# A change to a kernel

A Trainium2 kernel in Tile. Each change is traced through the code before it is run; then its result is given, and at the end why.

## The inputs

From the reference program:

~~~python
D_MODEL = 1024
BATCH = 1
SEQ = 512
DEPTH = 1
N_META = 16
ATT_HEADS = 4
ATT_HEAD_DIM = 64
ATT_V_DIM = 2 * ATT_HEAD_DIM
REC_HEADS = 4
REC_DK = 128
REC_DV = 128
ATT_WIDTH = ATT_HEADS * ATT_V_DIM
REC_WIDTH = REC_HEADS * REC_DV
MIX_WIDTH = ATT_WIDTH + REC_WIDTH
COL_SIZES = (
    ATT_HEADS * 2 * ATT_HEAD_DIM,
    ATT_HEADS * 2 * ATT_HEAD_DIM,
    ATT_WIDTH,
    REC_HEADS * REC_DK,
    REC_HEADS * REC_DK,
    REC_WIDTH,
    REC_WIDTH,
)
IN_COLS = sum(COL_SIZES)
SPLIT_POINTS = tuple(int(v) for v in np.cumsum(COL_SIZES)[:-1])
Q_BLOCK = 128
REC_CHUNK = 64
ROPE_THETA = 10000.0
PEER_HEADS = 8
PEER_QUERY_DIM = 256
N_KEYS = 128
N_EXPERTS = N_KEYS * N_KEYS
PEER_TOPK = 16
PEER_BLOCK = 128
EPS = 1e-6
DEPTH_2 = 4
N_MIXERS = 3
EXPAND = 2
D_INNER = EXPAND * D_MODEL
POOL_WINDOWS = (2, 4, 8, 16)
N_POOL_GROUPS = len(POOL_WINDOWS)
POOL_GROUP = D_INNER // N_POOL_GROUPS
CONV_WIDTH = 3
N_HEADS = 16
QK_NOPE_DIM = 128
QK_ROPE_DIM = 64
Q_LORA_RANK = 384
def setup_inputs(seed=0):
    out = dict(first_inputs(seed))
    for name, value in second_inputs(seed + 1).items():
        if name != "x":
            out[name + "_2"] = value
    return out
def setup_inputs(seed=0):
    import zlib
    import numpy as np
    out = dict(_drawn_inputs(seed))
    spreads = {}
    factors = {'diff_lambda_k2': 4.173,
     'pool_norm_2': 2.777,
     'pool_scale_2': 3.941,
     'conv_norm_2': 2.79,
     'mla_norm_2': 8.0,
     'mla_q_norm_2': 8.0,
     'mla_kv_norm_2': 8.0,
     'final_norm_2': 2.795}
    for name, (base, spread) in spreads.items():
        noise = np.random.default_rng([zlib.crc32(name.encode()), seed]).standard_normal(out[name].shape)
        drawn = base * np.exp(spread * noise) if base else spread * noise
        out[name] = __import__('jax').numpy.asarray(drawn.astype(out[name].dtype))
    for name, factor in factors.items():
        out[name] = (out[name] * factor).astype(out[name].dtype)
    return out
~~~

## The kernel

This version passes the check below. Parts that the changes do not touch are left out, as marked.

~~~python
import math
from contextlib import ExitStack
import numpy as np
import concourse.bass as bass
import concourse.tile as tile
from concourse import mybir
from concourse._compat import with_exitstack
F32 = mybir.dt.float32
F32R = mybir.dt.float32r
F16 = mybir.dt.float16
U32 = mybir.dt.uint32
U16 = mybir.dt.uint16
I32 = mybir.dt.int32
AF = mybir.ActivationFunctionType
OP = mybir.AluOpType
AX = mybir.AxisListType
PSUM = bass.MemoryType.PSUM
DRAM = bass.MemoryType.DRAM
NM = 16
S = 512
T = NM + S
D = 1024
KT = D // 128
H1 = 4
HD = 64
NH2 = 16
EPS = 1e-6
LAM_INIT = 0.8 - 0.6 * math.exp(-0.3 * 0)
ATT_SCALE2 = (128 + 64) ** -0.5
NEG = -1e30
GSCALE = 2.0 ** 14
MAGIC = 12582912.0
SHIFT = 18.0
FILL = 1.8
SIDE = 3.5
WINDOWS = (2, 4, 8, 16)
# ... lines 37 to 42 left out
CST_COLS = _n
# ... lines 44 to 50 left out
VEC_COLS = _n
SEGS = []
# ... lines 53 to 56 left out
NCAND = _o + 8
@with_exitstack
def tile_model(ctx: ExitStack, tc: tile.TileContext, xT, cst, vec, pos, w_in, w_tok, w_out, w_q, subk,
# ... lines 60 to 63 left out
    cp = ctx.enter_context(tc.tile_pool(name="cp", bufs=1))
    hp = ctx.enter_context(tc.tile_pool(name="hp", bufs=1))
    wp = ctx.enter_context(tc.tile_pool(name="wp", bufs=4))
    xp = ctx.enter_context(tc.tile_pool(name="xp", bufs=KT))
    np_ = ctx.enter_context(tc.tile_pool(name="np", bufs=1))
    pm = ctx.enter_context(tc.tile_pool(name="pm", bufs=8, space=PSUM))
    cs = cp.tile([128, CST_COLS - 2 * T - 8 * 128], F32, name="cs")
    vc = cp.tile([128, VEC_COLS], F32, name="vc")
    c0 = _c["perm"][0]
    def ccol(name):
        o, w = _c[name]
        if o > _c["lev"][0]:
            o -= 8 * 128
        return cs[:, o - c0:o - c0 + w]
    def vcol(name, i=0, n=1):
        o, w = _v[name]
        return vc[:, o + i:o + i + n]
    H = hp.tile([128, KT, T], F32, name="H")
# ... lines 82 to 88 left out
    ident = cp.tile([128, 128], F32, name="ident")
# ... lines 90 to 92 left out
    ones = cp.tile([128, 128], F32, name="ones")
    gpsimd.memset(ones, 1.0)
    mhalf = cp.tile([128, 64], F32, name="mhalf")
    gpsimd.memset(mhalf, -0.5)
    def ptile():
        return pm.tile([128, 512], F32, name="mm")
    def load_w(src, n=1024, pool=None, bufs=None):
        pool = pool or wp
        raw = wp.tile([128, 1024], F32, name="wraw", bufs=3)
        sync.dma_start(raw[:, :n], src)
        hi = pool.tile([128, 1024], F32R, name="whi", bufs=bufs)
        scalar.copy(hi[:, :n], raw[:, :n])
        lo = pool.tile([128, 1024], F32R, name="wlo", bufs=bufs)
        vector.tensor_sub(lo[:, :n], raw[:, :n], hi[:, :n].bitcast(F32))
        return hi, lo
    def mm3(ps, sh, sl, mh, ml, start, stop):
        tensor.matmul(ps, sh, mh, start=start, stop=False)
        tensor.matmul(ps, sh, ml, start=False, stop=False)
        tensor.matmul(ps, sl, mh, start=False, stop=stop)
    def mm_steps(ps, w, off, x, stride=128):
        hi, lo = w
        us = 3 * x[0][0].shape[1] / 2400.0
        for k, (xh, xl) in enumerate(x):
            o = off + k * stride
            mm3(ps, hi[:, o:o + 128], lo[:, o:o + 128], xh, xl, k == 0, k == len(x) - 1)
            yield us
    def mm_tile(*args, **kw):
        for _ in mm_steps(*args, **kw):
            pass
    def rstd(ss, n, scale):
        p = ss.shape[0]
        t = np_.tile([128, 32], F32, name="rs_t", bufs=2)
        vector.tensor_scalar(t[:p, :n], ss, scale, EPS, op0=OP.mult, op1=OP.add)
        r = np_.tile([128, 32], F32, name="rs_r", bufs=3)
        gpsimd.tensor_tensor(r[:p, :n], t[:p, :n], mhalf[:p, :n], op=OP.pow)
        return r
    def bcast_cols(ps, r, c, n=4, off=0):
        for t in range(n):
            tensor.matmul(ps[:, off + t * 128:off + (t + 1) * 128],
                          r[:, c + t:c + t + 1].to_broadcast([128, 128]), ident, start=True, stop=True)
    def sumsq(tiles):
        acc = None
        n = tiles[0].shape[1]
        for t in tiles:
            sq = np_.tile([128, T], F32, name="sq", bufs=2)
# ... lines 138 to 140 left out
            else:
                a2 = np_.tile([128, T], F32, name="acc", bufs=2)
# ... lines 143 to 145 left out
    def norm_r(tiles, width):
        acc = sumsq(tiles)
        ss = ptile()
        for t in range(4):
            tensor.matmul(ss[:, t:t + 1], acc[:, t * 128:(t + 1) * 128], ones[:, 0:1], start=True, stop=True)
        r = rstd(ss[:, 0:4], 4, 1.0 / width)
        pb = ptile()
        bcast_cols(pb, r, 0)
        rb = np_.tile([128, T], F32, name="rb", bufs=2)
        scalar.copy(rb[:, :512], pb)
        return r, rb[:, :512]
    def split(x32, n=512, tagp="x", pool=None, bufs=None):
        pool = pool or xp
        hi = pool.tile([128, T if tagp == "x" else n], F32R, name=tagp + "h", bufs=bufs)
        lo = pool.tile([128, T if tagp == "x" else n], F32R, name=tagp + "l", bufs=bufs)
        scalar.copy(hi[:, :n], x32)
        vector.tensor_sub(lo[:, :n], x32, hi[:, :n].bitcast(F32))
        return hi[:, :n], lo[:, :n]
    def split_scaled(src, wc, n=512):
        hi = xp.tile([128, T], F32R, name="xh")
        lo = xp.tile([128, T], F32R, name="xl")
        scalar.activation(hi[:, :n], src, AF.Copy, scale=wc)
        vector.scalar_tensor_tensor(lo[:, :n], src, wc, hi[:, :n].bitcast(F32), op0=OP.mult, op1=OP.subtract)
        return hi[:, :n], lo[:, :n]
    def out_steps(wsrc, parts):
        for dp in range(4):
            w = load_w(wsrc[dp])
            for e in range(2):
                ps = ptile()
                yield from mm_steps(ps, w, e * 512, parts)
                vector.tensor_tensor(h[2 * dp + e], h[2 * dp + e], ps, op=OP.add)
    def accumulate_out(wsrc, parts):
        for _ in out_steps(wsrc, parts):
            pass
    def finish(tiles):
        for t in range(KT):
            sync.dma_start(out[t], tiles[t])
    def token_mix():
        with tc.tile_pool(name="b1", bufs=1, reuse_waits="tile") as bp:
            def at(name="a"):
                return bp.tile([128, T], F32, name="a", bufs=20)
            cossin = bp.tile([128, 2 * T], F32, name="cossin")
            sync.dma_start(cossin, cst[:, 0:2 * T])
            levf = bp.tile([128, 8 * 128], F32, name="AT", bufs=2)
            sync.dma_start(levf, cst[:, l0:l0 + 8 * 128])
            cos, sin = cossin[:, :T], cossin[:, T:]
            lev = bp.tile([128, 8, 128], U16, name="lev")
            vector.tensor_copy(lev, levf.rearrange("p (a b) -> p a b", a=8))
            def small_exp(x, n):
                e = bp.tile([128, 16], F32, name="se", bufs=2)
                scalar.activation(e[:, :n], x, AF.Sigmoid)
                scalar.activation(e[:, 8:8 + n], x, AF.Sigmoid, scale=-1.0)
                vector.reciprocal(e[:, 8:8 + n], e[:, 8:8 + n])
                vector.tensor_tensor(x, e[:, :n], e[:, 8:8 + n], op=OP.mult)
            sm = bp.tile([128, 40], F32, name="sm")
# ... lines 201 to 228 left out
            rt = bp.tile([128, 16], F32, name="rt")
            gpsimd.memset(rt, 0.0)
            vector.tensor_scalar(rt[:NM, 5:6], ss[:NM, 0:1], 1.0 / D, EPS, op0=OP.mult, op1=OP.add)
            vector.tensor_scalar(rt[:, 6:10], ss[:, 1:5], 1.0 / D, EPS, op0=OP.mult, op1=OP.add)
            gpsimd.tensor_tensor(rt[:NM, 0:1], rt[:NM, 5:6], mhalf[:NM, 0:1], op=OP.pow)
            gpsimd.tensor_tensor(rt[:, 1:5], rt[:, 6:10], mhalf[:, 0:4], op=OP.pow)
            rq8 = bp.tile([128, 4], F32, name="rq8")
            vector.tensor_scalar(rq8, rt[:, 1:5], HD ** -0.5, None, op0=OP.mult)
            rq8n = bp.tile([128, 4], F32, name="rq8n")
            vector.tensor_scalar(rq8n, rt[:, 1:5], -(HD ** -0.5), None, op0=OP.mult)
            rb = bp.tile([128, T], F32, name="rb1")
            pb = ptile()
            tensor.matmul(pb[:, 0:NM], rt[:, 0:1].to_broadcast([128, 128]), ident[:, 0:NM], start=True, stop=True)
            scalar.copy(rb[:, 0:NM], pb[:, 0:NM])
            pb = ptile()
            bcast_cols(pb, rt, 1)
            scalar.copy(rb[:, NM:], pb)
            def proj_real(c, x=xs):
                w = load_w(w_in[c])
                ps = ptile()
                mm_tile(ps, w, 0, [(a[:, NM:], b[:, NM:]) for a, b in xs])
                return ps
            def proj_all(c):
                w = load_w(w_in[c])
                res = []
                for s in range(2):
                    ps = ptile()
                    sl = slice(264 * s, 264 * (s + 1))
                    mm_tile(ps[:, :264], w, 0, [(a[:, sl], b[:, sl]) for a, b in xs])
                    res.append((ps[:, :264], sl))
                return res
            def proj_tok(i):
                v = bp.tile([128, 5, 512], F32, name="vt", bufs=2)
                ws = [load_w(w_tok[i, k2]) for k2 in range(4)]
                for t in range(5):
                    ps = ptile()
                    m = NM if t == 0 else 128
                    sl = slice(0, NM) if t == 0 else slice(NM + (t - 1) * 128, NM + t * 128)
                    for kt in range(KT):
                        hi, lo = ws[kt // 2]
                        wsl = slice((kt % 2) * 512, (kt % 2) * 512 + 512)
                        mm3(ps[:m], xs[kt][0][:, sl], xs[kt][1][:, sl], hi[:, wsl], lo[:, wsl],
                            kt == 0, kt == KT - 1)
                    scalar.activation(v[:m, t], ps[:m], AF.Copy, scale=rt[:m, t:t + 1])
                return v
            def rec_proj(hd):
                kf, f, q = at(), at(), at()
                for ps, sl in proj_all(16 + hd):
                    vector.tensor_tensor(f[:, sl], ps, rb[:, sl], op=OP.mult)
                scalar.activation(f, f, AF.Sigmoid)
                vector.tensor_scalar(f, f, omlb[:, hd:hd + 1], lb[:, hd:hd + 1], op0=OP.mult, op1=OP.add)
                vector.tensor_scalar(kf, f, -1.0, 1.0, op0=OP.mult, op1=OP.add)
                ps = proj_real(12 + hd)
                silu_to(q[:, :512], ps, rb[:, NM:])
                return kf, f, q
            def silu_to(dst, ps, rbs):
                vector.tensor_tensor(dst, ps, rbs, op=OP.mult)
                sg = at()
                scalar.activation(sg[:, :512], dst, AF.Sigmoid)
                gpsimd.tensor_tensor(dst, dst, sg[:, :512], op=OP.mult)
            def pairs_of(t, b):
                return t.rearrange("p (n two b) -> p n two b", two=2, b=b)
            def rec_head(hd, kf, f, q):
                AT = bp.tile([128, 4, 512], F32, name="AT", bufs=2)
                ATm = bp.tile([NM, 512], F32, name="ATm", bufs=2)
                qv = q[:, :512]
                tiles = [slice(NM + j * 128, NM + (j + 1) * 128) for j in range(4)]
                pd = ptile()
                for j in range(4):
# ... lines 298 to 306 left out
                while b < 512:
# ... lines 308 to 337 left out
                    if b < 256:
                        nt = bp.tile([128, T // 2], F32, name="tot", bufs=4)
# ... lines 340 to 344 left out
                pl = ptile()
                tensor.matmul(pl[:NM], kf[:, :NM], qv, start=True, stop=True)
                scalar.copy(ATm, pl[:NM])
                yield
                po = ptile()
                vs = slice(hd * 128, (hd + 1) * 128)
                tensor.matmul(po, vr[:NM, 0, vs], ATm, start=True, stop=False)
                for j in range(4):
                    tensor.matmul(po[:, j * 128:], vr[:, j + 1, vs], AT[:, j, :512 - j * 128], start=False, stop=j == 3)
                yield from head_norm(4 + hd, po, vcol("recn", hd))
            def rope(ps, sl, dst, dsl, mul_r):
                n = sl.stop - sl.start
                raw = at()
                if mul_r:
                    vector.tensor_tensor(raw[:, :n], ps, rb[:, sl], op=OP.mult)
                else:
                    scalar.copy(raw[:, :n], ps)
                pr = ptile()
                tensor.matmul(pr[:, :n], ccol("perm"), raw[:, :n], start=True, stop=True)
                t1 = at()
                vector.tensor_tensor(t1[:, :n], pr[:, :n], sin[:, sl], op=OP.mult)
                gpsimd.tensor_tensor(raw[:, :n], raw[:, :n], cos[:, sl], op=OP.mult)
                vector.tensor_tensor(dst[:, dsl], raw[:, :n], t1[:, :n], op=OP.add)
            def att_k(hd):
                kT = at()
                for ps, sl in proj_all(4 + hd):
                    rope(ps, sl, kT, sl, True)
                return kT
            def att_q(hd):
                qT = at()
                rope(proj_real(hd), slice(NM, T), qT, slice(0, S), False)
                return qT
            def att_head(hd, kT, qT):
                po = ptile()
                for i in range(4):
                    nk = NM + (i + 1) * 128
                    pr = []
                    cf = bp.tile([128, 12], F32, name="cf", bufs=6)
                    for p in range(2):
                        rows = slice(p * 64, (p + 1) * 64)
                        lq = qT[rows, i * 128:(i + 1) * 128]
                        s = at()
                        ps = ptile()
                        n0 = min(nk, 512)
                        tensor.matmul(ps[:, :n0], lq, kT[rows, :n0], start=True, stop=True)
                        scalar.copy(s[:, :nk - 128], ps[:, :nk - 128])
                        m0 = n0 - (nk - 128)
                        vector.tensor_tensor(s[:, nk - 128:n0], ps[:, nk - 128:n0], ccol("causal")[:, :m0], op=OP.add)
                        if nk > 512:
                            ps = ptile()
                            tensor.matmul(ps[:, :nk - 512], lq, kT[rows, 512:nk], start=True, stop=True)
                            vector.tensor_tensor(s[:, 512:nk], ps[:, :nk - 512], ccol("causal")[:, m0:], op=OP.add)
                        vector.reduce_max(cf[:, p:p + 1], s[:, :nk], axis=AX.X)
                        vector.tensor_scalar(cf[:, p:p + 1], cf[:, p:p + 1], rq8n[:, i:i + 1], -SHIFT,
                                             op0=OP.mult, op1=OP.add)
                        scalar.activation(s[:, :nk], s[:, :nk], AF.Sigmoid, bias=cf[:, p:p + 1],
                                          scale=rq8[:, i:i + 1], accum_out=cf[:, 4 + p:5 + p])
                        pr.append(s)
                        yield
                    vector.reciprocal(cf[:, 6:8], cf[:, 4:6])
                    vector.tensor_tensor(cf[:, 8:9], cf[:, 7:8], neglam, op=OP.mult)
                    vector.tensor_scalar(pr[1][:, :nk], pr[1][:, :nk], cf[:, 8:9], None, op0=OP.mult)
                    w = pr[0]
                    vector.scalar_tensor_tensor(w[:, :nk], pr[0][:, :nk], cf[:, 6:7], pr[1][:, :nk],
                                                op0=OP.mult, op1=OP.add)
                    yield
                    pt = ptile()
                    for j in range(i + 1):
                        tensor.transpose(pt[:, j * 128:(j + 1) * 128], w[:, NM + j * 128:NM + (j + 1) * 128], ident)
                    pt2 = ptile()
                    tensor.transpose(pt2[:NM, :128], w[:, :NM], ident)
                    wT = at()
                    scalar.copy(wT[:, :nk - NM], pt[:, :nk - NM])
                    wm = bp.tile([NM, 128], F32, name="wm", bufs=2)
                    scalar.copy(wm, pt2[:NM, :128])
                    yield
                    vs = slice(hd * 128, (hd + 1) * 128)
                    qs = slice(i * 128, (i + 1) * 128)
                    tensor.matmul(po[:, qs], va[:NM, 0, vs], wm, start=True, stop=False)
                    for j in range(i + 1):
                        tensor.matmul(po[:, qs], va[:, j + 1, vs], wT[:, j * 128:(j + 1) * 128], start=False,
                                      stop=j == i)
                yield from head_norm(hd, po, subw)
            heads = [None] * 8
            rgs = [None] * 4
            def head_norm(i, po, wc):
# ... lines 431 to 442 left out
                vector.scalar_tensor_tensor(o[:, :512], o[:, :512], wc, pb, op0=OP.mult, op1=OP.mult)
                heads[i] = o
                yield
            def gate_proj(hd):
                sg = at()
                silu_to(sg[:, :512], proj_real(24 + hd), rb[:, NM:])
                rgs[hd] = sg
            live = []
            def advance(n=1):
                for _ in range(n):
                    for g in list(live):
                        if next(g, live) is live:
                            live.remove(g)
            vr = proj_tok(1)
            cur = rec_proj(0)
            live.append(rec_head(0, *cur))
            cur = rec_proj(1)
            live.append(rec_head(1, *cur))
            advance(2)
            va = proj_tok(0)
            advance(6)
            cur = rec_proj(2)
            advance(6)
            live.append(rec_head(2, *cur))
            cur = rec_proj(3)
            live.append(rec_head(3, *cur))
            for hd in range(4):
                kT = att_k(hd)
                advance(2)
                qT = att_q(hd)
                advance(2)
                live.append(att_head(hd, kT, qT))
                advance(3)
                gate_proj(hd)
                advance(3)
            while live:
                advance()
            mixed = []
            for i, o in enumerate(heads):
                if i >= 4:
                    vector.tensor_tensor(o[:, :512], o[:, :512], rgs[i - 4][:, :512], op=OP.mult)
                mixed.append(split(o[:, :512]))
            for dt in range(KT):
                w = load_w(w_out[dt])
                ps = ptile()
                mm_tile(ps, w, 0, mixed)
                vector.tensor_tensor(h[dt], h[dt], ps, op=OP.add)
    def peer():
        with tc.tile_pool(name="ped", bufs=1, space=DRAM, reuse_waits="tile") as dp:
            hid_d = dp.tile([32, 128, 4, 512], F32, name="hid_d")
            g_d = dp.tile([32, 128, 16, 4, 32], F32, name="g_d")
            with tc.tile_pool(name="pe", bufs=1, reuse_waits="tile") as bp:
                peer_u(bp, hid_d, g_d)
                peer_v(bp, hid_d, g_d)
    def peer_u(bp, hid_d, g_d):
        sk = bp.tile([128, 16, 128], F32, name="b8", bufs=2)
        sync.dma_start(sk, subk)
        xw = [split_scaled(h[kt], vcol("ffn", kt)) for kt in range(KT)]
        r, rb = norm_r(h, D)
        iota50 = bp.tile([128, NCAND], F32, name="iota50")
        gpsimd.iota(iota50, pattern=[[1, NCAND]], base=0, channel_multiplier=0,
                    allow_small_or_imprecise_dtypes=True)
        iota16 = bp.tile([128, 128], F16, name="iota16")
        gpsimd.iota(iota16, pattern=[[1, 128]], base=0, channel_multiplier=0,
                    allow_small_or_imprecise_dtypes=True)
        sv = [bp.tile([128, 8, 2, 16], F32, name="sv%d" % t) for t in range(4)]
        si = [bp.tile([128, 8, 2, 16], U32, name="si%d" % t) for t in range(4)]
        def list_scores(c, q):
# ... lines 511 to 514 left out
            for t in range(4):
# ... lines 516 to 518 left out
                rep = bp.tile([128, 128], F32, name="rep", bufs=2)
# ... lines 520 to 525 left out
        for c in range(16):
# ... lines 527 to 531 left out
            last = bp.tile([128, 512], F32, name="qT", bufs=3)
# ... lines 533 to 535 left out
        for kt in range(KT):
            t = np_.tile([128, T], F32, name="sq", bufs=2)
            vector.scalar_tensor_tensor(t[:, :512], h[kt], vcol("ffn", kt), rb, op0=OP.mult, op1=OP.mult)
            xn.append(split(t[:, :512]))
        iT = bp.tile([128, 512], F32, name="iT")
        jT = bp.tile([128, 512], F32, name="jT")
        gT = bp.tile([128, 512], F32, name="gT")
        gL = bp.tile([128, 512], F32, name="gL")
        def topk(tt):
            ts_ = slice(tt * 128, (tt + 1) * 128)
            svt = sv[tt]
            sf = bp.tile([128, 8, 2, 16], F32, name="sf", bufs=1)
            vector.tensor_copy(sf, si[tt])
            cand = bp.tile([128, 8, NCAND], F32, name="cand", bufs=1)
            ecand = bp.tile([128, 8, NCAND], F32, name="ecand", bufs=1)
# ... lines 551 to 561 left out
            tv = bp.tile([128, 8, 16], F32, name="tv", bufs=2)
            tp = bp.tile([128, 8, 16], U32, name="tp", bufs=2)
            for hd in range(8):
                rep = bp.tile([128, 128], F32, name="rep", bufs=2)
# ... lines 566 to 571 left out
            tpf = bp.tile([128, 8, 16], F32, name="tpf", bufs=1)
            vector.tensor_copy(tpf, tp)
            ex = bp.tile([128, 8, 16], F32, name="ex", bufs=2)
            for hd in range(0, 8, 2):
                oh = bp.tile([128, 2, 16, NCAND], F32, name="b8", bufs=2)
# ... lines 577 to 583 left out
            exi = bp.tile([128, 2, 128], I32, name="exi", bufs=1)
            ij = bp.tile([128, 3, 128], F32, name="ij", bufs=2)
# ... lines 586 to 593 left out
            z = bp.tile([128, 16], F32, name="z", bufs=2)
# ... lines 595 to 604 left out
            g16 = bp.tile([128, 128], F16, name="g16", bufs=1)
# ... lines 606 to 608 left out
        def gates(nb):
            stg = bp.tile([128, 128, 32], F32, name="stg", bufs=2)
            for q4 in range(8):
                ohs = []
                for q in range(4):
                    n = nb * 32 + q4 * 4 + q
                    oj = bp.tile([128, 128], F16, name="oj", bufs=8)
                    oi = bp.tile([128, 2, 128], F16, name="oi", bufs=8)
# ... lines 617 to 630 left out
        def u_tile(e):
            w = load_w(u_t[e])
            ps = ptile()
            mm_tile(ps, w, 0, xn)
            hid = bp.tile([128, 512], F32, name="hid", bufs=4)
            scalar.activation(hid, ps, AF.Gelu)
            scalar.dma_start(hid_d[e // 4, :, e % 4], hid)
        def select():
            for tt in range(4):
                yield from topk(tt)
                for nb in range(4):
                    yield from gates(tt * 4 + nb)
        side = select()
        us = 0.0
# ... lines 645 to 649 left out
        for _ in side:
            pass
    def peer_v(bp, hid_d, g_d):
        acc = [ptile() for _ in range(KT)]
        for gr in range(32):
            gg = bp.tile([128, 16, 4, 32], F32, name="stg", bufs=2)
            sync.dma_start(gg, g_d[gr])
            hh = bp.tile([128, 4, 512], F32, name="b8", bufs=2)
            sync.dma_start(hh, hid_d[gr])
            for q in range(4):
                e = gr * 4 + q
                w = load_w(v_t[e])
                m = np_.tile([128, T], F32, name="sq", bufs=2)
# ... lines 663 to 670 left out
    def norm_in_place(name):
        r, rb = norm_r(h, D)
        for kt in range(KT):
            vector.scalar_tensor_tensor(h[kt], h[kt], vcol(name, kt), rb, op0=OP.mult, op1=OP.mult)
    def pool_layer(L):
        with tc.tile_pool(name="pl", bufs=1, reuse_waits="tile") as bp:
            xw = [split_scaled(h[kt], vcol("pool%d" % L, kt)) for kt in range(KT)]
            r, rb = norm_r(h, D)
            def u_part(g):
                res = []
                w = WINDOWS[g]
                for c in range(4):
# ... lines 683 to 685 left out
                    u = bp.tile([128, T], F32, name="u", bufs=4)
# ... lines 687 to 689 left out
                    while k < w:
                        s2 = bp.tile([128, T], F32, name="s", bufs=3)
# ... lines 692 to 694 left out
                    p = bp.tile([128, 512], F32, name="p", bufs=2)
                    vector.scalar_tensor_tensor(p, s[:, NM:], 1.0 / w, u[:, NM:], op0=OP.mult, op1=OP.subtract)
                    f = bp.tile([128, 16], F32, name="f", bufs=2)
# ... lines 698 to 701 left out
            def z_part(g):
                res = []
                for c in range(4):
                    wt = load_w(pw_in[L, 16 + g * 4 + c])
                    ps = ptile()
                    mm_tile(ps, wt, 0, xw)
                    z = bp.tile([128, 512], F32, name="zz", bufs=5)
                    vector.tensor_tensor(z, ps, rb, op=OP.mult)
                    scalar.activation(z, z, AF.Silu)
                    res.append(z)
                return res
            def grp_part(g, pooled, z):
                res = []
                for c2 in range(2):
                    wt = load_w(pw_grp[L, g, c2])
                    for e in range(2):
                        c = 2 * c2 + e
                        ps = ptile()
                        mm_tile(ps, wt, e * 512, pooled)
                        vector.scalar_tensor_tensor(z[c], ps, vcol("ps%d" % L, g * 4 + c), z[c], op0=OP.mult, op1=OP.mult)
                        res.append(split(z[c], tagp="mx", pool=bp, bufs=6))
                return res
# ... lines 724 to 730 left out
    def conv_layer():
        with tc.tile_pool(name="cl", bufs=1, reuse_waits="tile") as bp:
            xw = [split_scaled(h[kt], vcol("conv", kt)) for kt in range(KT)]
            r, rb = norm_r(h, D)
            rb2 = bp.tile([128, 512], F32, name="rb2")
            vector.tensor_tensor(rb2, rb, rb, op=OP.mult)
            def proj(c):
                wt = load_w(cw_in[c])
                ps = ptile()
                mm_tile(ps, wt, 0, xw)
                return ps
            mixed = []
            for c in range(16):
                pc = proj(16 + c)
                t1 = bp.tile([128, 512], F32, name="t1", bufs=3)
                scalar.copy(t1, pc)
                ph = proj(32 + c)
                ch = bp.tile([128, T], F32, name="ch", bufs=2)
# ... lines 749 to 751 left out
                y = bp.tile([128, 512], F32, name="y", bufs=3)
# ... lines 753 to 756 left out
                z = bp.tile([128, 512], F32, name="zz", bufs=3)
# ... lines 758 to 767 left out
    def mla_layer():
        with tc.tile_pool(name="ml", bufs=1, reuse_waits="tile") as bp:
            def tt():
                return bp.tile([128, 512], F32, name="t", bufs=18)
            xw = [split_scaled(h[kt], vcol("mla", kt)) for kt in range(KT)]
            r, rb = norm_r(h, D)
            posi = bp.tile([128, 512], I32, name="t", bufs=18)
# ... lines 775 to 788 left out
            cos = bp.tile([128, 512], F32, name="cos")
            sin = bp.tile([128, 512], F32, name="sin")
            scalar.activation(sin, ang, AF.Sin)
            sgn = bp.tile([128, 2], F32, name="sgn")
# ... lines 793 to 798 left out
            def rope(src, dst):
                pr = ptile()
                tensor.matmul(pr, ccol("perm"), src, start=True, stop=True)
                t1 = np_.tile([128, T], F32, name="sq", bufs=2)[:, :512]
                vector.tensor_tensor(t1, pr, sin, op=OP.mult)
                vector.tensor_tensor(src, src, cos, op=OP.mult)
                vector.tensor_tensor(dst, src, t1, op=OP.add)
# ... lines 806 to 813 left out
            krt = bp.tile([128, 512], F32, name="krt")
            rope(lat[5], krt)
            for c in range(5):
                hi = bp.tile([128, 512], F32R, name="lth", bufs=5)
                lo = bp.tile([128, 512], F32R, name="ltl", bufs=5)
# ... lines 819 to 824 left out
            rqs = bp.tile([128, 8], F32, name="rqs")
            rqn = bp.tile([128, 4], F32, name="rqn")
# ... lines 827 to 829 left out
            rkvb = bp.tile([128, 512], F32, name="rkvb")
# ... lines 831 to 834 left out
            def query(e):
                w = load_w(mw_q[e], 384)
                ps = ptile()
                yield from mm_steps(ps, w, 0, ql)
                t = tt()
                scalar.copy(t, ps)
                qn[e] = t
            def query_rope(e2):
                w = load_w(mw_q[NH2 + e2], 384)
                ps = ptile()
                yield from mm_steps(ps, w, 0, ql)
                t0 = tt()
                scalar.copy(t0, ps)
                yield 0.0
                t = tt()
                rope(t0, t)
                qr[e2] = t
            def keys(e):
                w = load_w(mw_k[e], 256)
                ps = ptile()
                yield from mm_steps(ps, w, 0, kvl)
                t = tt()
                vector.tensor_tensor(t, ps, rkvb, op=OP.mult)
                kn[e] = t
            def values(e2):
                hi, lo = load_w(mw_v[e2], 512)
                v = bp.tile([128, 4, 256], F32, name="vv", bufs=3)
                for t in range(4):
                    ps = ptile()
                    tsl = slice(t * 128, (t + 1) * 128)
                    for k in range(2):
                        ks = slice(k * 256, (k + 1) * 256)
                        mm3(ps[:, :256], kvl[k][0][:, tsl], kvl[k][1][:, tsl], hi[:, ks], lo[:, ks], k == 0, k == 1)
                    scalar.activation(v[:, t], ps[:, :256], AF.Copy, scale=rqs[:, 4 + t:5 + t])
                    yield 0.66
                vv[e2] = v
            def gate(e):
                wt = load_w(mw_in[6 + e])
                ps = ptile()
                yield from mm_steps(ps, wt, 0, xw)
                z = tt()
                vector.tensor_tensor(z, ps, rb, op=OP.mult)
                sg = np_.tile([128, T], F32, name="sq", bufs=2)
                scalar.activation(sg[:, :512], z, AF.Sigmoid)
                gpsimd.tensor_tensor(z, z, sg[:, :512], op=OP.mult)
                zz[e] = z
            def project(g):
                parts = [mixed.pop(4 * g + q) for q in range(4)]
                yield from out_steps(mw_out[g], parts)
            st = {}
            def unit_a(e, i):
# ... lines 886 to 892 left out
                cf = bp.tile([128, 4], F32, name="cf", bufs=8)
# ... lines 894 to 901 left out
            def unit_b(e, i):
                s = st[e, i]
                nk = (i + 1) * 128
                pt = ptile()
                for j in range(i + 1):
                    tensor.transpose(pt[:, j * 128:(j + 1) * 128], s[:, j * 128:(j + 1) * 128], ident)
                sT = tt()
                scalar.copy(sT[:, :nk], pt[:, :nk])
                st[e, i] = sT
            po = {}
            def unit_c(e, i):
                sT = st.pop((e, i))
                if i == 0:
                    po[e] = ptile()
                qs = slice(i * 128, (i + 1) * 128)
                v = vv[e // 2]
                for j in range(i + 1):
                    tensor.matmul(po[e][:, qs], v[:, j, e % 2 * 128:(e % 2 + 1) * 128], sT[:, j * 128:(j + 1) * 128],
                                  start=j == 0, stop=j == i)
            def base():
                yield from values(0)
                yield from query_rope(0)
                yield from query(0)
                yield from keys(0)
                yield from query(1)
                yield from keys(1)
                yield from gate(0)
                for e in range(16):
                    while at_head[0] < e:
                        yield None
                    if e + 2 < 16:
                        if e % 2 == 0:
                            yield from values(e // 2 + 1)
                            yield from query_rope(e // 2 + 1)
                        yield from query(e + 2)
                        yield from keys(e + 2)
                    if e + 1 < 16:
                        yield from gate(e + 1)
            feed = [base()]
            turn = [0]
            def pull(us):
                while us > 0 and feed:
                    blocked = 0
                    for _ in range(len(feed)):
                        turn[0] += 1
                        g = feed[turn[0] % len(feed)]
                        c = next(g, feed)
                        if c is feed:
                            feed.remove(g)
                            break
                        if c is None:
                            blocked += 1
                            continue
                        us -= c
                        break
                    if blocked and blocked >= len(feed):
                        return
            def need(*tests):
                while not all(k in d for d, k in tests):
                    pull(0.5)
            units = [(e, i) for e in range(16) for i in range(4)]
            for u in range(-2, 64):
                if u + 2 < 64:
                    e, i = units[u + 2]
                    need((qn, e), (kn, e), (qr, e // 2), (vv, e // 2))
                    unit_a(e, i)
                    pull(FILL)
                if 0 <= u + 1 < 64:
                    unit_b(*units[u + 1])
# ... lines 971 to 988 left out
        if stop is None or name in stop:
            f()
    finish(h)
_ARGS = ["xT", "cst", "vec", "pos", "w_in", "w_tok", "w_out", "w_q", "subk", "u_t", "v_t", "pw_in", "pw_grp",
# ... lines 993 to 996 left out
    def put(name, a):
        o, w = _c[name]
        c[:, o:o + w] = a
# ... lines 1000 to 1019 left out
def _tiles(w, k, n=128):
    K, N = w.shape
    return np.ascontiguousarray(w.reshape(K // 128, 128, N // n, n).transpose(2, 1, 0, 3)).reshape(N // n, 128, -1)
def _pack(inp):
# ... lines 1024 to 1029 left out
    def put(name, v, i=0):
        v = v.reshape(-1, 128).T
        o = _v[name][0] + i
        vec[:, o:o + v.shape[1]] = v
# ... lines 1034 to 1047 left out
    put("subln", g["diff_subln_w"])
    for i, n in enumerate(("q1", "k1", "q2", "k2")):
        o = _v["lam"][0] + i
        vec[:HD, o] = g["diff_lambda_" + n][0]
    a["vec"] = vec
    a["pos"] = g["positions_2"].reshape(1, S)
    w = g["w_in"][0]
    a["w_in"] = _tiles(w, 8)
    tok = np.stack([w[:, 1024:1536], w[:, 2560:3072]])
    a["w_tok"] = tok.reshape(2, 4, 2, 128, 512).transpose(0, 1, 3, 2, 4).reshape(2, 4, 128, 1024)
    a["w_out"] = _tiles(g["w_out"][0], 8)
    a["w_q"] = _tiles(g["peer_w_query"][0], 8)
    a["subk"] = g["peer_subkeys"][0].reshape(16, 128, 128).transpose(2, 0, 1)
    a["u_t"] = g["peer_u"][0].reshape(128, 128, 8, 128).transpose(0, 3, 2, 1).reshape(128, 128, 1024)
    a["v_t"] = g["peer_v"][0].reshape(128, 128, 1024)
    a["pw_in"] = np.stack([_tiles(g["pool_w_in_2"][l], 8) for l in range(2)])
    def pairs(w):
        t = _tiles(w, 4)
        return t.reshape(-1, 2, 128, 512).transpose(0, 2, 1, 3).reshape(-1, 128, 1024)
    def quarters(w):
        return np.stack([pairs(w[i * 512:(i + 1) * 512]) for i in range(4)])
    a["pw_grp"] = np.stack([np.stack([pairs(g["pool_w_grp_2"][l, i]) for i in range(4)]) for l in range(2)])
    a["pw_out"] = np.stack([quarters(g["pool_w_out_2"][l]) for l in range(2)])
    a["cw_in"] = _tiles(g["conv_w_in_2"][0], 8)
    a["cw_out"] = quarters(g["conv_w_out_2"][0])
    w = g["mla_w_in_2"][0]
    a["mw_in"] = _tiles(np.concatenate([w[:, :640], w[:, 640:704], w[:, 640:704], w[:, 704:]], 1), 8)
    w = g["mla_w_q_up_2"][0].reshape(384, 16, 192)
    nope = _tiles(w[:, :, :128].reshape(384, -1), 3)
    rope = _tiles(np.ascontiguousarray(w[:, :, 128:]).reshape(384, -1), 3)
    a["mw_q"] = np.concatenate([nope, rope], 0)
    w = g["mla_w_kv_up_2"][0].reshape(256, 16, 256)
    a["mw_k"] = _tiles(np.ascontiguousarray(w[:, :, :128]).reshape(256, -1), 2)
    v = np.ascontiguousarray(w[:, :, 128:]).reshape(2, 128, 8, 256)
    a["mw_v"] = v.transpose(2, 1, 0, 3).reshape(8, 128, 512)
    a["mw_out"] = quarters(g["mla_w_out_2"][0])
    return {k: np.ascontiguousarray(a[k]) for k in _ARGS}
def kernel(**inputs):
# ... lines 1086 to 1091 left out
    for name in _ARGS:
        arrays[f"in_{name}_dram"] = packed[name]
        args.append(nc.dram_tensor(f"in_{name}_dram", packed[name].shape, mybir.dt.from_np(packed[name].dtype),
                                   kind="ExternalInput").ap())
    args.append(nc.dram_tensor("out_0_dram", (KT, 128, S), F32, kind="ExternalOutput").ap())
# ... lines 1097 to 1102 left out
~~~

## The check

Each version is built for the chip and then run in the instruction-level simulator with its race detector on. The run must end, and the outputs must be finite and agree with the reference within bounds. A version can fail by a data race, a semaphore race, a deadlock, NaN or inf, wrong values, a read of memory that it has not written, or a refusal by the build. The simulator fills memory that was never written with NaN and refuses most reads of bytes that still belong to an earlier tile. Tile gives a tile its slot at its first write; tiles of one tag take their slots in the order in which the code first writes them, while other ready work may be reordered; a deadlock over slots is found when the kernel is built.

## Change 1, to the kernel above

~~~diff
--- before.py
+++ after.py
@@ -32,7 +32,8 @@
 MAGIC = 12582912.0
 SHIFT = 18.0
 FILL = 1.8
-SIDE = 3.5
+FILL1 = 0.9
+SIDE = 3.7
 WINDOWS = (2, 4, 8, 16)
 _c = {}
 _n = 0
@@ -177,6 +178,26 @@
     def accumulate_out(wsrc, parts):
         for _ in out_steps(wsrc, parts):
             pass
+    def puller(feed):
+        turn = [0]
+        def pull(us):
+            while us > 0 and feed:
+                blocked = 0
+                for _ in range(len(feed)):
+                    turn[0] += 1
+                    g = feed[turn[0] % len(feed)]
+                    c = next(g, feed)
+                    if c is feed:
+                        feed.remove(g)
+                        break
+                    if c is None:
+                        blocked += 1
+                        continue
+                    us -= c
+                    break
+                if blocked and blocked >= len(feed):
+                    return
+        return pull
     def finish(tiles):
         for t in range(KT):
             sync.dma_start(out[t], tiles[t])
@@ -243,10 +264,10 @@
             pb = ptile()
             bcast_cols(pb, rt, 1)
             scalar.copy(rb[:, NM:], pb)
-            def proj_real(c, x=xs):
+            def proj_real(c):
                 w = load_w(w_in[c])
                 ps = ptile()
-                mm_tile(ps, w, 0, [(a[:, NM:], b[:, NM:]) for a, b in xs])
+                yield from mm_steps(ps, w, 0, [(a[:, NM:], b[:, NM:]) for a, b in xs])
                 return ps
             def proj_all(c):
                 w = load_w(w_in[c])
@@ -254,11 +275,10 @@
                 for s in range(2):
                     ps = ptile()
                     sl = slice(264 * s, 264 * (s + 1))
-                    mm_tile(ps[:, :264], w, 0, [(a[:, sl], b[:, sl]) for a, b in xs])
+                    yield from mm_steps(ps[:, :264], w, 0, [(a[:, sl], b[:, sl]) for a, b in xs])
                     res.append((ps[:, :264], sl))
                 return res
-            def proj_tok(i):
-                v = bp.tile([128, 5, 512], F32, name="vt", bufs=2)
+            def proj_tok(i, v):
                 ws = [load_w(w_tok[i, k2]) for k2 in range(4)]
                 for t in range(5):
                     ps = ptile()
@@ -269,18 +289,19 @@
                         wsl = slice((kt % 2) * 512, (kt % 2) * 512 + 512)
                         mm3(ps[:m], xs[kt][0][:, sl], xs[kt][1][:, sl], hi[:, wsl], lo[:, wsl],
                             kt == 0, kt == KT - 1)
+                        yield 0.64
                     scalar.activation(v[:m, t], ps[:m], AF.Copy, scale=rt[:m, t:t + 1])
-                return v
+                have.add(i)
             def rec_proj(hd):
                 kf, f, q = at(), at(), at()
-                for ps, sl in proj_all(16 + hd):
+                for ps, sl in (yield from proj_all(16 + hd)):
                     vector.tensor_tensor(f[:, sl], ps, rb[:, sl], op=OP.mult)
                 scalar.activation(f, f, AF.Sigmoid)
                 vector.tensor_scalar(f, f, omlb[:, hd:hd + 1], lb[:, hd:hd + 1], op0=OP.mult, op1=OP.add)
                 vector.tensor_scalar(kf, f, -1.0, 1.0, op0=OP.mult, op1=OP.add)
-                ps = proj_real(12 + hd)
+                ps = yield from proj_real(12 + hd)
                 silu_to(q[:, :512], ps, rb[:, NM:])
-                return kf, f, q
+                ready.append(rec_head(hd, kf, f, q))
             def silu_to(dst, ps, rbs):
                 vector.tensor_tensor(dst, ps, rbs, op=OP.mult)
                 sg = at()
@@ -346,6 +367,8 @@
                 tensor.matmul(pl[:NM], kf[:, :NM], qv, start=True, stop=True)
                 scalar.copy(ATm, pl[:NM])
                 yield
+                while 1 not in have:
+                    yield
                 po = ptile()
                 vs = slice(hd * 128, (hd + 1) * 128)
                 tensor.matmul(po, vr[:NM, 0, vs], ATm, start=True, stop=False)
@@ -365,16 +388,16 @@
                 vector.tensor_tensor(t1[:, :n], pr[:, :n], sin[:, sl], op=OP.mult)
                 gpsimd.tensor_tensor(raw[:, :n], raw[:, :n], cos[:, sl], op=OP.mult)
                 vector.tensor_tensor(dst[:, dsl], raw[:, :n], t1[:, :n], op=OP.add)
-            def att_k(hd):
-                kT = at()
-                for ps, sl in proj_all(4 + hd):
+            def att_proj(hd):
+                kT, qT = at(), at()
+                for ps, sl in (yield from proj_all(4 + hd)):
                     rope(ps, sl, kT, sl, True)
-                return kT
-            def att_q(hd):
-                qT = at()
-                rope(proj_real(hd), slice(NM, T), qT, slice(0, S), False)
-                return qT
+                ps = yield from proj_real(hd)
+                rope(ps, slice(NM, T), qT, slice(0, S), False)
+                ready.append(att_head(hd, kT, qT))
             def att_head(hd, kT, qT):
+                while 0 not in have:
+                    yield
                 po = ptile()
                 for i in range(4):
                     nk = NM + (i + 1) * 128
@@ -445,48 +468,50 @@
                 yield
             def gate_proj(hd):
                 sg = at()
-                silu_to(sg[:, :512], proj_real(24 + hd), rb[:, NM:])
+                ps = yield from proj_real(24 + hd)
+                silu_to(sg[:, :512], ps, rb[:, NM:])
                 rgs[hd] = sg
-            live = []
-            def advance(n=1):
-                for _ in range(n):
-                    for g in list(live):
-                        if next(g, live) is live:
-                            live.remove(g)
-            vr = proj_tok(1)
-            cur = rec_proj(0)
-            live.append(rec_head(0, *cur))
-            cur = rec_proj(1)
-            live.append(rec_head(1, *cur))
-            advance(2)
-            va = proj_tok(0)
-            advance(6)
-            cur = rec_proj(2)
-            advance(6)
-            live.append(rec_head(2, *cur))
-            cur = rec_proj(3)
-            live.append(rec_head(3, *cur))
-            for hd in range(4):
-                kT = att_k(hd)
-                advance(2)
-                qT = att_q(hd)
-                advance(2)
-                live.append(att_head(hd, kT, qT))
-                advance(3)
-                gate_proj(hd)
-                advance(3)
-            while live:
-                advance()
-            mixed = []
-            for i, o in enumerate(heads):
-                if i >= 4:
-                    vector.tensor_tensor(o[:, :512], o[:, :512], rgs[i - 4][:, :512], op=OP.mult)
-                mixed.append(split(o[:, :512]))
-            for dt in range(KT):
-                w = load_w(w_out[dt])
-                ps = ptile()
-                mm_tile(ps, w, 0, mixed)
-                vector.tensor_tensor(h[dt], h[dt], ps, op=OP.add)
+            vr = bp.tile([128, 5, 512], F32, name="vt", bufs=2)
+            va = bp.tile([128, 5, 512], F32, name="vt", bufs=2)
+            live, ready, have = [], [], set()
+            def base():
+                def throttle():
+                    while len(ready) > 1:
+                        yield None
+                yield from rec_proj(0)
+                yield from rec_proj(1)
+                yield from proj_tok(1, vr)
+                yield from att_proj(0)
+                yield from proj_tok(0, va)
+                for hd in (2, 3):
+                    yield from throttle()
+                    yield from rec_proj(hd)
+                    yield from throttle()
+                    yield from att_proj(hd - 1)
+                yield from throttle()
+                yield from att_proj(3)
+                for hd in range(4):
+                    yield from gate_proj(hd)
+                while None in heads[4:]:
+                    yield None
+                parts = []
+                for hd in range(4):
+                    o = heads[4 + hd]
+                    vector.tensor_tensor(o[:, :512], o[:, :512], rgs[hd][:, :512], op=OP.mult)
+                    parts.append(split(o[:, :512]))
+                yield from out_steps(w_out[1], parts)
+            feed = [base()]
+            pull = puller(feed)
+            while feed or live or ready:
+                while ready and len(live) < 3:
+                    live.append(ready.pop(0))
+                if not live:
+                    pull(1.0)
+                for g in list(live):
+                    if next(g, live) is live:
+                        live.remove(g)
+                    pull(FILL1)
+            accumulate_out(w_out[0], [split(o[:, :512]) for o in heads[:4]])
     def peer():
         with tc.tile_pool(name="ped", bufs=1, space=DRAM, reuse_waits="tile") as dp:
             hid_d = dp.tile([32, 128, 4, 512], F32, name="hid_d")
@@ -938,24 +963,7 @@
                     if e + 1 < 16:
                         yield from gate(e + 1)
             feed = [base()]
-            turn = [0]
-            def pull(us):
-                while us > 0 and feed:
-                    blocked = 0
-                    for _ in range(len(feed)):
-                        turn[0] += 1
-                        g = feed[turn[0] % len(feed)]
-                        c = next(g, feed)
-                        if c is feed:
-                            feed.remove(g)
-                            break
-                        if c is None:
-                            blocked += 1
-                            continue
-                        us -= c
-                        break
-                    if blocked and blocked >= len(feed):
-                        return
+            pull = puller(feed)
             def need(*tests):
                 while not all(k in d for d, k in tests):
                     pull(0.5)
@@ -1055,7 +1063,6 @@
     a["w_in"] = _tiles(w, 8)
     tok = np.stack([w[:, 1024:1536], w[:, 2560:3072]])
     a["w_tok"] = tok.reshape(2, 4, 2, 128, 512).transpose(0, 1, 3, 2, 4).reshape(2, 4, 128, 1024)
-    a["w_out"] = _tiles(g["w_out"][0], 8)
     a["w_q"] = _tiles(g["peer_w_query"][0], 8)
     a["subk"] = g["peer_subkeys"][0].reshape(16, 128, 128).transpose(2, 0, 1)
     a["u_t"] = g["peer_u"][0].reshape(128, 128, 8, 128).transpose(0, 3, 2, 1).reshape(128, 128, 1024)
@@ -1066,6 +1073,8 @@
         return t.reshape(-1, 2, 128, 512).transpose(0, 2, 1, 3).reshape(-1, 128, 1024)
     def quarters(w):
         return np.stack([pairs(w[i * 512:(i + 1) * 512]) for i in range(4)])
+    w = g["w_out"][0]
+    a["w_out"] = np.stack([pairs(w[:512]), pairs(w[512:])])
     a["pw_grp"] = np.stack([np.stack([pairs(g["pool_w_grp_2"][l, i]) for i in range(4)]) for l in range(2)])
     a["pw_out"] = np.stack([quarters(g["pool_w_out_2"][l]) for l in range(2)])
     a["cw_in"] = _tiles(g["conv_w_in_2"][0], 8)
~~~

### Trace

1. The hunks in order.
 - `FILL1 = 0.9` is added and `SIDE` goes from 3.5 to 3.7. These are build-time pacing numbers.
 - `puller(feed)` is lifted out of `mla_layer` and has its own `turn`.
 - `proj_real`, `proj_all`, `proj_tok` and `rec_proj` become generators. They touch PSUM tag `mm` (8 slots), `whi`/`wlo` (4), `wraw` (3) and tag `a` (20).
 - `rec_head` spins on `1 not in have`. `att_head` spins on `0 not in have`.
 - `att_k` and `att_q` merge into `att_proj`.
 - The `vt` tiles are created by the caller.
 - A feed/live/ready scheduler replaces `advance`.
 - The output projection is split into `w_out[1]` (recurrent heads) and `w_out[0]` (attention heads), through `out_steps`.
 - `_pack` repacks `w_out` as two stacks of `pairs`.

2. Is the `w_out` layout what `out_steps` reads? For a 512 by 1024 half, `_tiles(w, 4)` gives (8, 128, 512), indexed [column tile, row in k block, k*128+n]. `reshape(-1, 2, 128, 512).transpose(0, 2, 1, 3)` gives [dp, p, e, 512], flattened to (4, 128, 1024).
 The reader takes `w = load_w(wsrc[dp])` with offset `e * 512` and then `o = off + k * stride`, for k = 0..3. That is column tile 2*dp+e and k block k.
 First trip, dp=0, e=0: columns 0..127, added to `h[0]`. Last trip, dp=3, e=1: column offset 512 of the fourth pair, added to `h[7]`.
 Rows 0..511 are heads 0..3 and rows 512..1023 are heads 4..7, as in the old `mixed` order. `w_out[1]` meets heads 4..7 and `w_out[0]` meets `heads[:4]`. The shape is taken from `packed[name].shape`. `w` is rebound to `mla_w_in_2` before its next printed use. The two layouts agree.

3. Are the values complete? Each `h[2*dp+e]` gets two additions, one per half. `parts` multiplies heads 4..7 by `rgs[hd]` with the same index as the old `rgs[i - 4]`. Before that, `while None in heads[4:]: yield None` holds the base until every recurrent `head_norm` has run `heads[i] = o`, and all four `gate_proj` calls precede it in `base`. The attention heads are read only after `while feed or live or ready` ends. Every head is set before it is read.

4. Who writes `vr` and `va` before they are read? `scalar.activation(v[:m, t], ...)` is their only printed writer, and `have.add(i)` follows the t = 0..4 loop. `proj_tok(1, vr)` adds 1 and `proj_tok(0, va)` adds 0. `rec_head` reads `vr` after `while 1 not in have`, and `att_head` reads `va` after `while 0 not in have`.
 At t=0 only 16 rows are written, and the reads there are `vr[:NM, 0, vs]` and `va[:NM, 0, vs]`. Two `vt` slots serve two tiles, and behind these guards, with these rows, no NaN filler is read here.

5. Can the Python loop spin for ever?
 First trips: `live` is empty, so `pull(1.0)` drives `rec_proj(0)` until `ready` holds `rec_head(0)`.
 Middle: `rec_head(0)`, `rec_head(1)` and `att_head(0)` may all be live and spinning, but each is followed by `pull(FILL1)`. The base is not throttled before both `proj_tok` calls have ended, so `have` fills.
 Later `throttle()` yields None while two heads are ready. `pull` then sees `blocked >= len(feed)` and returns, and the live heads go on. A head that ends makes room, because `while ready and len(live) < 3` pops one.
 End: the base waits for heads 4..7, all by then finished or in `live` or `ready`. The loop terminates.

6. `live.remove(g)` runs over `list(live)`, and `next(g, live) is live` is a sentinel test. `for ps, sl in (yield from proj_all(...))` receives the returned list. `puller` closes over the same `feed` list object that `mla_layer` passes, so a later append to that list would be seen.

7. Weights: does an open `proj_tok` collide with another loader? It holds four `whi`/`wlo` pairs out of four. In this phase only the single `base` generator calls `load_w`, so the next load comes after the last matmul on `ws`. `wraw` is freed by the split. The count of four holds.

8. Tag `xh`/`xl`, 8 slots of `xp`: eight are held by `xs` (its construction is not printed). The four splits in `base` come after the last `gate_proj`, when every read of `xs` has been written in code. They take four freed slots, and the four final splits take the others. No tile is requested while its predecessor still has a later reader.

9. PSUM. A projection now holds a bank across yields while heads use the PE. The accumulation group is alone in its own tile, and tiles of `ptile()` are a full 2 KiB bank. The Trainium skill's PSUM page says `first_mm` clears bits of one whole bank in the written quadrants, so an interleaved group in another bank keeps its bits.
 Bank count at a heavy point: three `att_head` `po` tiles, `pt` and `pt2` of one of them, and one `base` accumulator make 6. In `proj_all` the first half is held beside the second, making 7. `rope` adds `pr` only after both halves have ended, in one uninterrupted stretch. `rec_head` and `head_norm` bodies are partly left out, so their banks cannot be counted. The printed total fits in 8.

10. Small tags with three attention heads live: `cf` has 6 slots, and each head holds one per i, so 3. `wm` has 2 slots, each held from the copy to the next step's `tensor.matmul(po[:, qs], va[:NM, 0, vs], wm, ...)`. Could three heads stand at that yield together and block? A third `wm` write would wait, but the first head's matmul needs only tiles already written (`wm`, `va`, `po`), and ready work may go ahead of the blocked write. No cycle forms from `wm`.

11. Tag `AT`, 2 slots, also used by `levf`: `levf` dies at the copy into `lev`. `rec_head(2)` becomes ready only after `proj_tok(1)`, `att_proj(0)`, `proj_tok(0)` and `rec_proj(2)`, some 20+9+20+9 pulls after `rec_proj(1)`, at one to three per round. That is about 25 rounds or more, and heads 0 and 1 should have ended. The number of yields in `rec_head` is left out.

12. Tag `a`, 20 slots, is the tightest. A 512-column step costs 0.64, so `pull(0.9)` makes two steps, and 264-column steps (0.33) go three per pull. With three heads live, an `att_proj` lasts about three rounds and a gate about 1.3.
 Near the gates, `ready` can hold `att_head(2)` and `att_head(3)`, 2 tiles each. Finished heads: two recurrent and one attention, 3. `rec_head(2)` and `rec_head(3)`: up to 3 each from `kf, f, q`. `att_head(1)`: `kT`, `qT` and two `s`, 4. That is 3+6+4+4 = 17, and each gate adds `rgs[hd]` plus one passing `sg`.

13. Does that exceed 20 in code order? If `rec_head(2)` ends as `att_proj(3)` does, its three tiles become one and `att_head(2)` goes live with up to 4: 4 finished + 3 + 4 + 4 + 2 = 17. Four gates would bring 21 at a moment when every head is at its widest.
 Heads are at 4 only at one yield in four and at 3 at the other three, so 19 to 20 is typical. `f` may be released early, and the `rec_head` lines that would show it are left out.
 A blocked `sg` also need not close a cycle: the `wT` matmul of an attention head and the `pl` matmul of `rec_head` free slots of `a` without writing a new one. A slot deadlock is possible but not shown.

14. Other engines' rules: no new instruction type appears. GpSimd still reads SBUF only (`dst`, `sg`). Vector `out_steps` takes one PSUM input, `ps`. `SIDE` only changes how many `select` steps stand between `u_tile` calls, and `for _ in side: pass` drains the rest.

15. Weighing: layout, values, guards and termination close on printed lines. The riskiest new access is the read of `vr`/`va` by a head begun before its projection, closed by `while 1 not in have` and `while 0 not in have`. What remains is slot pressure on tag `a` around the unthrottled gates, which would show as a deadlock at build. The forecast is a pass, with D as the main alternative.

Verdict before the run: it passes the check (chance of passing: 69 in 100).

### Result

The version passed the check.

## Why change 1 passed

A near version read memory that it had not written, or went out of bounds:

~~~text
RuntimeError: Attempt to read data for sbuf tensor vt_217 (id: 53) accessed memory that's uninitialized
~~~

From that version to this one:

~~~diff
--- before.py
+++ after.py
@@ -33,5 +33,5 @@
 SHIFT = 18.0
 FILL = 1.8
-FILL1 = 1.5
+FILL1 = 0.9
 SIDE = 3.7
 WINDOWS = (2, 4, 8, 16)
@@ -292,4 +292,5 @@
                         yield 0.64
                     scalar.activation(v[:m, t], ps[:m], AF.Copy, scale=rt[:m, t:t + 1])
+                have.add(i)
             def rec_proj(hd):
                 kf, f, q = at(), at(), at()
@@ -367,4 +368,6 @@
                 scalar.copy(ATm, pl[:NM])
                 yield
+                while 1 not in have:
+                    yield
                 po = ptile()
                 vs = slice(hd * 128, (hd + 1) * 128)
@@ -394,4 +397,6 @@
                 ready.append(att_head(hd, kT, qT))
             def att_head(hd, kT, qT):
+                while 0 not in have:
+                    yield
                 po = ptile()
                 for i in range(4):
@@ -469,5 +474,5 @@
             vr = bp.tile([128, 5, 512], F32, name="vt", bufs=2)
             va = bp.tile([128, 5, 512], F32, name="vt", bufs=2)
-            live, ready = [], []
+            live, ready, have = [], [], set()
             def base():
                 def throttle():
~~~

A generator head can be advanced past its first use of the value tiles while `base` is still writing them. `rec_head(0)` goes live after `rec_proj(0)`, yet `vr` is complete only after `rec_proj(1)` and the 40 steps of `proj_tok(1, vr)`. `att_head(0)` goes live while `proj_tok(0, va)` is still to come. Tile derives dependencies from the order in which the instructions are written, so a matmul written before the `scalar.activation(v[:m, t], ...)` calls has no writer to wait for.

What keeps it right is `have.add(i)` after the loop over t, with `while 1 not in have` before the `vr` matmuls and `while 0 not in have` before those on `va`. While a head spins, `pull(FILL1)` keeps `base` moving, and no `throttle()` comes before both `proj_tok` calls.

The near version lacked exactly these lines and read uninitialised bytes of `vt_217`. Both tiles carry the tag `vt`, so the message does not say which; `vr` is likely. Its `FILL1 = 1.5` is not the protection: 0.9 feeds `base` more slowly, which by itself makes an early read more likely. The kernel before the change ran `vr = proj_tok(1)` and `va = proj_tok(0)` whole before the heads' reads. The deciding rule comes from the code and the message.

On a chip. No chip run of this version is shown, and a pass in the simulator leaves that open.

The trace in hindsight. The forecast was right. Steps 4 and 5 decided it: the guards put every read of `vr` and `va` after the writes, and the spinning cannot stall `base`. Step 5 is false where it says that `rec_head(0)`, `rec_head(1)` and `att_head(0)` may all be spinning: `att_head(0)` is made only after `proj_tok(1, vr)` has run `have.add(1)`, so by then the recurrent heads no longer wait; its conclusion stands. Step 10 is false where it says the first head's matmul "needs only tiles already written (`wm`, `va`, `po`)": at i = 0 that matmul is the first write of `po`, so it also needs a free slot of `mm`. The recounts in steps 9, 12 and 13 hold. Steps 9, 11 and 13 rested on left-out lines of `rec_head` and `head_norm`. The pass settles the doubts about slots of `AT`, `a`, `wm` and `mm` for this build; the near version's message shows step 4 named the real risk.

To carry over. When straight-line producer calls become generators interleaved with their consumers, check that every consumer's first read is held, in the order the code writes instructions, until the producer's last write, and that the hold still lets the producer advance.
